# A change to a kernel

A Trainium2 kernel in Tile. Each change is traced through the code before it is run; then its result is given, and at the end why.

## The inputs

From the reference program:

~~~python
D_MODEL = 1024
BATCH = 1
SEQ = 1024
DEPTH = 1
DEC_BATCH = 8
DEC_SEQ = 8
PAST_LEN = 256
PAGE_SIZE = 128
RET_HEADS = 4
RET_DK = 128
RET_DV = 256
RET_QK = RET_HEADS * RET_DK
RET_V = RET_HEADS * RET_DV
RET_CHUNK = 128
ROPE_BASE = 10000.0
POOL_WINDOWS = (2, 4, 8, 16)
POOL_GROUPS = 4
POOL_GDIM = 128
POOL_WIDTH = POOL_GROUPS * POOL_GDIM
POOL_BUF = 15
NSA_HEADS = 8
NSA_KV_HEADS = 2
NSA_GROUP = NSA_HEADS // NSA_KV_HEADS
NSA_DH = 64
NSA_WIDTH = NSA_HEADS * NSA_DH
NSA_KV = NSA_KV_HEADS * NSA_DH
L_CMP = 32
L_SEL = 64
N_SEL = 16
WINDOW = 512
Q_BLOCK = 128
FORCE_SCORE = 1e4
N_BUCKETS = 32
MAX_DIST = 128
EPS = 1e-6
IN_SIZES = (RET_QK, RET_QK, RET_V, RET_V,
            POOL_WIDTH, POOL_WIDTH,
            NSA_WIDTH, NSA_KV, NSA_KV, NSA_KV, NSA_KV, NSA_KV, NSA_KV, 3 * NSA_HEADS, NSA_WIDTH,
            3 * D_MODEL)
D_IN = sum(IN_SIZES)
kernel_name = "hybrid_retention_pool_nsa_decoder_step"
~~~

The reference program's inputs, by name, type and shape:

~~~text
x_prompt: float32 [1, 1024, 1024]
x_sample: float32 [8, 8, 1024]
state_ret: float32 [1, 8, 4, 128, 256]
state_pool: float32 [1, 8, 15, 512]
cache_win: float32 [1, 8, 256, 2, 2, 64]
cache_cmp: float32 [1, 20, 128, 2, 2, 64]
cache_sel: float32 [1, 20, 128, 2, 2, 64]
page_table: int32 [8, 2]
norm_gain: float32 [1, 1024]
w_in: float32 [1, 1024, 8984]
w_pool: float32 [1, 4, 128, 128]
pool_scale: float32 [1, 512]
pe_cmp: float32 [1, 32, 2, 2, 64]
w_ck: float32 [1, 64, 64]
w_cv: float32 [1, 64, 64]
w_br_a: float32 [1, 1024, 1024]
w_br_b: float32 [1, 512, 1024]
w_br_c: float32 [1, 512, 1024]
w_out: float32 [1, 1024, 1024]
rel_bias: float32 [32, 8]
final_gain: float32 [1024]
~~~

## The kernel

This version passes the check below. Parts that the changes do not touch are left out, as marked.

~~~python
# ... lines 1 to 5 stand in the diff
from concourse import mybir
F32 = mybir.dt.float32
F16 = mybir.dt.float16
BF16 = mybir.dt.bfloat16
I32 = mybir.dt.int32
AF = mybir.ActivationFunctionType
ALU = mybir.AluOpType
PSUM = bass.MemoryType.PSUM
DRAM = bass.MemoryType.DRAM
P = 128
# ... lines 16 to 30 left out
C_RET = 0
C_RG = 2048
C_PU = 3072
C_PG = 3584
C_NQ = 4096
C_KV = 4608
C_NG = 5400
C_MG = 5912
# ... lines 39 to 43 left out
def shape_constants():
# ... lines 45 to 80 left out
    c["c_rv"] = rv.astype(f32)
    sm = np.zeros((64, 4), f32)
    sm[js, js // 8 % 4] = 1.0
    c["c_seq"] = sm
    pc = np.zeros((P, 4, 16), np.float64)
    for g, w in enumerate((2, 4, 8, 16)):
# ... lines 87 to 92 stand in the diff
        self.nc = tc.nc
        self.d = d
        self.ctx = ctx
        self.stage = stage
        self.n = 0
        self.post = None
    def nm(self, s):
        self.n += 1
        return f"{s}_{self.n}"
    def pool(self, es, name, bufs=1, space=None, side=None):
        kw = {"reuse_waits": "tile"}
        if space is not None:
            kw["space"] = space
        if side is not None:
            kw["side"] = side
        return es.enter_context(self.tc.tile_pool(name=name, bufs=bufs, **kw))
    def run(self):
        ctx = self.ctx
        right = ExitStack()
        self.setup(ctx)
        with ExitStack() as es:
            self.kvstore(es)
            with ExitStack() as e1:
                self.phase_kv(e1)
            rp = self.pool(right, "gate", side="right")
            self.ga = rp.tile([P, 8, 17, 2, 64], F16, name="ga")
            self.gc = rp.tile([P, 4, 17, 2, 64], F16, name="gc")
# ... lines 120 to 128 stand in the diff
                self.retention(es, self.pool(es, "rps", bufs=1, space=PSUM))
            self.gb = self.pool(right, "gbp", side="right").tile([P, 4, 17, 2, 64], F16, name="gb")
            with ExitStack() as es:
                ps = self.pool(es, "sps", bufs=1, space=PSUM)
                sp = self.pool(es, "smp", bufs=1)
                pool = self.pooling(es, ps)
                next(pool)
                self.sample_attention(sp, ps)
                next(pool, None)
        with ExitStack() as es:
            self.output(es, right)
        if self.post:
            self.post(self)
    def wsplit(self, hi, lo, raw):
        nc = self.nc
        nc.scalar.activation(hi, raw, AF.Copy, scale=WS)
        nc.vector.scalar_tensor_tensor(lo, raw, WS, hi, op0=ALU.mult, op1=ALU.subtract)
    def load_c(self, *srcs):
        nc = self.nc
        raw = self.wp.tile([P, 1024], F32, tag="raw", name=self.nm("raw"), bufs=3)
        o = 0
        for src in srcs:
            n = src.shape[0]
            nc.sync.dma_start(raw[:, o:o + n].rearrange("p (k c) -> p k c", c=P),
                              src.rearrange("(k p) c -> p k c", p=P))
            o += n
        hi = self.wp.tile([P, 8, P], F16, tag="whi", name=self.nm("whi"), bufs=3)
        lo = self.wp.tile([P, 8, P], F16, tag="wlo", name=self.nm("wlo"), bufs=3)
        self.wsplit(hi.rearrange("p k c -> p (k c)"), lo.rearrange("p k c -> p (k c)"), raw)
        return hi, lo
    def load_t(self, pool, cols, tag, bufs, out=None, spare=(), between=None):
        nc = self.nc
        n = sum(x[1] for x in cols)
        hi, lo = out or [pool.tile([P, 8, n], F16, tag=tag + x, name=self.nm(tag + x), bufs=bufs) for x in "hl"]
        w = self.d["w_in"][0]
        for k in range(8):
# ... lines 165 to 169 left out
                raw = self.wp.tile([P, 1024], F32, tag="raw", name=self.nm("raw"), bufs=3)
            o = 0
            for c0, m in cols:
                nc.sync.dma_start(raw[:, o:o + m], w[k * P:(k + 1) * P, c0:c0 + m])
                o += m
            self.wsplit(hi[:, k, :], lo[:, k, :], raw[:, :n])
        return hi, lo
    def proj_t(self, out, hi, lo, t, c0, n):
        nc = self.nc
        m = self.tm(t)
        if t == 8:
            return self.cols2(out, self.xh[:, :, 1024:NTOK], self.xl[:, :, 1024:NTOK], hi, lo, c0, n)
        for k in range(8):
            xh = self.xh[:, k, t * P:t * P + m]
            xl = self.xl[:, k, t * P:t * P + m]
            nc.tensor.matmul(out, xh, hi[:, k, c0:c0 + n], start=(k == 0), stop=False)
            nc.tensor.matmul(out, xh, lo[:, k, c0:c0 + n], start=False, stop=False)
            nc.tensor.matmul(out, xl, hi[:, k, c0:c0 + n], start=False, stop=(k == 7))
    def cols2(self, out, xh, xl, hi, lo, c0, n):
        nc = self.nc
        n2 = n // 2
        for k in range(8):
            for a, b, c in ((xh, hi, 0), (xh, lo, 1), (xl, hi, 2)):
                for s in range(2):
# ... lines 194 to 202 stand in the diff
            nc.tensor.matmul(out, hi[:, k, :], xl, start=False, stop=False)
            nc.tensor.matmul(out, lo[:, k, :], xh, start=False, stop=(k == 7))
    def evac(self, out, c0, ps, n, m):
        nc = self.nc
        if m == P:
            nc.scalar.activation(out[:, c0:c0 + n], ps[:, :n], AF.Copy, scale=IWS)
            return
        for s in range(2):
            nc.scalar.activation(out[:64, c0 + s * (n // 2):c0 + (s + 1) * (n // 2)], ps[s * 64:s * 64 + 64, :n // 2],
# ... lines 212 to 215 left out
    def setup(self, es):
# ... lines 217 to 222 left out
        self.ident = cp.tile([P, P], F32, name="ident")
# ... lines 224 to 229 left out
    def norm_tile(self, xp, ps, gain, t):
# ... lines 231 to 234 left out
        if t == 0:
# ... lines 236 to 238 left out
            nc.sync.dma_start(self.ident, d["c_ident"])
            nc.sync.dma_start(self.a4, d["c_a4"])
            nc.vector.tensor_copy(self.id16, self.ident)
# ... lines 242 to 255 left out
        for q in range(2):
            tp = ps.tile([P, 4, P], F32, tag="tk", name=self.nm("tp"), bufs=2)
            for k in range(4):
                kk = q * 4 + k
                nc.tensor.transpose(tp[:, k, :m], xs[:m, kk * P:(kk + 1) * P], self.ident[:m, :m])
            hi = self.xh[:, q * 4:q * 4 + 4, t * P:t * P + m]
            lo = self.xl[:, q * 4:q * 4 + 4, t * P:t * P + m]
            nc.scalar.copy(hi, tp[:, :, :m])
            nc.vector.tensor_tensor(lo, tp[:, :, :m], hi, op=ALU.subtract)
    def rsqrt(self, out, ss, scale):
        nc = self.nc
        m = out.shape[0]
        nc.vector.tensor_scalar(out, ss, scale, 1e-6, op0=ALU.mult, op1=ALU.add)
        nc.gpsimd.tensor_tensor(out, out, self.half[:m], op=ALU.pow)
    def kvstore(self, es):
# ... lines 271 to 274 left out
        self.vst = ac.tile([P, 8, 2, 2, 2, 64], F16, name="vst")
# ... lines 276 to 293 left out
    def bias_tables(self, bp, ps):
# ... lines 295 to 299 left out
        pt = ps.tile([P, 512], F32, tag="pj", name="btp", bufs=3)
        oh = []
        for s in range(4):
            oh.append(bp.tile([33, 512], F32, tag="oh", name=self.nm("oh"), bufs=4))
# ... lines 304 to 313 left out
        nc.vector.tensor_copy(self.idb, self.ident)
# ... lines 315 to 318 left out
        for c in range(4):
            tr = bp.tile([P, 2, 256], F32, tag="tr", name=self.nm("tr"), bufs=1)
            nc.sync.dma_start(tr, self.bt_ap(Y0 - 127 + 2 * c * NY, [[1, P], [NY, 2], [1, 256]]))
            nc.gpsimd.tensor_copy(self.tnear[:, 2 * c:2 * c + 2], tr[:, :, ::-1])
# ... lines 323 to 349 left out
        ps = self.pool(es, "kps", bufs=1, space=PSUM)
# ... lines 351 to 371 left out
    def cmp_prompt(self, kp, ps, cmt):
# ... lines 373 to 376 left out
        for g in range(2):
# ... lines 378 to 380 left out
            nc.scalar.copy(self.kcst[:, g, 0, :], kc)
            nc.vector.tensor_tensor(self.kcst[:, g, 1, :], kc, self.kcst[:, g, 0, :], op=ALU.subtract)
            vc = ps.tile([P, 64], F32, tag="kc", name=self.nm("vc"), bufs=2)
            nc.tensor.matmul(vc, cmr[gr].rearrange("p a c -> p (a c)"), self.wcvd[gr], start=True, stop=True)
            for r in range(4):
                rr = slice(r * 32, r * 32 + 32)
                nc.scalar.copy(self.vbd[rr, g, 0, r, :], vc[rr])
                nc.vector.tensor_tensor(self.vbd[rr, g, 1, r, :], vc[rr], self.vbd[rr, g, 0, r, :], op=ALU.subtract)
    def kv_tile(self, kp, bp, ps, kh, kl, cmt, t):
# ... lines 390 to 392 left out
        pa = ps.tile([P, 512], F32, tag="pj", name=self.nm("pj"), bufs=3)
        self.proj_t(pa, kh, kl, t, 0, 512)
        self.evac(kvz, 0, pa, 512, m)
        pb = ps.tile([P, 512], F32, tag="pj", name=self.nm("pj"), bufs=3)
# ... lines 397 to 413 left out
        for br in range(2):
# ... lines 415 to 420 left out
            nc.scalar.copy(khi, kin)
            nc.vector.tensor_tensor(klo, kin, khi, op=ALU.subtract)
# ... lines 423 to 433 left out
        if t < 8:
            for br in range(2):
                vin = kvz[:, 384 + 256 * br:512 + 256 * br].rearrange("p (g c) -> p g c", c=64)
                nc.scalar.copy(self.vst[:, t, br, :, 0], vin)
                nc.vector.tensor_tensor(self.vst[:, t, br, :, 1], vin, self.vst[:, t, br, :, 0], op=ALU.subtract)
        else:
            for br in range(2):
# ... lines 441 to 443 left out
                nc.scalar.copy(vt[:, :, 0], vin)
                nc.vector.tensor_tensor(vt[:, :, 1], vin, vt[:, :, 0], op=ALU.subtract)
# ... lines 446 to 471 left out
    def q_tile(self, kp, ps, qh, ql, t):
# ... lines 473 to 475 left out
        pq = ps.tile([P, 512], F32, tag="pj", name=self.nm("pj"), bufs=3)
        self.proj_t(pq, qh, ql, t, 0, 512)
        qs = kp.tile([P, 8, 2, 64], F16, tag="qs", name=self.nm("qs"))
        if t < 8:
            pqv = pq.rearrange("p (h c) -> p h c", c=64)
            nc.scalar.activation(qs[:, :, 0, :], pqv, AF.Copy, scale=IWS)
            nc.vector.scalar_tensor_tensor(qs[:, :, 1, :], pqv, IWS, qs[:, :, 0, :], op0=ALU.mult,
                                           op1=ALU.subtract)
        else:
# ... lines 485 to 487 left out
            nc.scalar.copy(qs[:64], qz[:, :, None, :].to_broadcast([64, 8, 2, 64]))
            qt = kp.tile([P, 8, 2, 64], F16, tag="qs", name=self.nm("qs"))
            nc.vector.tensor_tensor(qt[:64, :, 0, :], qz, qs[:64, :, 0, :], op=ALU.subtract)
# ... lines 491 to 493 left out
        if t < 8:
            nc.scalar.copy(self.qst[:, :, rows], tq)
            return
        for h in range(8):
            nc.tensor.transpose(tq[:64, h, 64:], qt[:64, h, 0], self.id16[:64, :64])
# ... lines 499 to 532 stand in the diff
            for hl in range(2):
                nc.tensor.matmul(s[:, h, :], self.qst[:, h, rows], self.kcst[:, h // 4, hl, :],
                                 start=(hl == 0), stop=(hl == 1))
# ... lines 536 to 541 stand in the diff
        nc.vector.tensor_tensor(sc, sc, st[:, 0, :, None].to_broadcast([P, 8, 32]), op=ALU.subtract)
# ... lines 543 to 554 stand in the diff
            og = o[:, 4 * g:4 * g + 4, :].rearrange("p h c -> p (h c)")
# ... lines 556 to 569 stand in the diff
        w0 = max(0, i - 4) * P
        nw = nk - w0
        near = min(2, i + 1) * P
        far_s, far_w = nk - near, nw - near
        nfs = -(-far_s // 512)
        s = sp.tile([P, 1664], F32, tag="S", name=self.nm("S"), bufs=3)
        st = sp.tile([P, 8], F32, tag="hst", name=self.nm("hst"), bufs=4)
        pn = ps.tile([P, 2, 256], F32, tag="s", name=self.nm("pn"), bufs=3)
        for br in range(2):
            for hl in range(2):
                nc.tensor.matmul(pn[:, br, :near], q, self.kst[:, br * 4 + g * 2 + hl, nk - near:nk],
                                 start=(hl == 0), stop=(hl == 1))
# ... lines 582 to 590 stand in the diff
            for hl in range(2):
                nc.tensor.matmul(pw[:, :far_w], q, self.kst[:, 4 + g * 2 + hl, w0:w0 + far_w],
                                 start=(hl == 0), stop=(hl == 1 and i < 4))
# ... lines 594 to 599 stand in the diff
            for hl in range(2):
                nc.tensor.matmul(pf[:, :n], q, self.kst[:, g * 2 + hl, 512 * c:512 * c + n], start=(hl == 0),
# ... lines 602 to 637 stand in the diff
        nc = self.nc
        gt = self.gate[:, i, 8:24].rearrange("p (b h) -> p b h", h=8)[:, :, 4 * g:4 * g + 4]
        self.norm_gates(l[:, 2], l[:, 0], l[:, 1], gt)
        ob = sp.tile([P, 2, 4, 64], F32, tag="ob", name=self.nm("ob"), bufs=1)
        f = l[:, 2].rearrange("p b h -> p (b h)")[:, :, None].to_broadcast([P, 8, 64])
        nc.vector.tensor_tensor(ob.rearrange("p b h c -> p (b h) c"), o.rearrange("p b h c -> p (b h) c"), f,
                                op=ALU.mult)
        nc.gpsimd.tensor_tensor(ob[:, 0], ob[:, 0], oc[:, 4 * g:4 * g + 4, :], op=ALU.add)
        nc.gpsimd.tensor_tensor(ob[:, 0], ob[:, 0], ob[:, 1], op=ALU.add)
# ... lines 647 to 656 stand in the diff
        f = dst.rearrange("p j s a c -> p j s (a c)").bitcast(F32)[:, js, cs, :]
        t = pool.tile([P, nj, ncs * 64], F32, tag="gtmp", name=self.nm("gtmp"))
        f = f.rearrange("p j s c -> p j (s c)")
        if isinstance(src, list):
            for a in range(nj):
                for q in range(2):
# ... lines 663 to 668 left out
        tv = t.rearrange("p j (s c) -> p j s c", c=64)
        nc.scalar.copy(dst[:, js, cs, 0, :], tv)
        nc.gpsimd.tensor_tensor(dst[:, js, cs, 1, :], tv, dst[:, js, cs, 0, :], op=ALU.subtract)
    def gcf(self):
        return self.gc.rearrange("p j s a c -> p j s (a c)").bitcast(F32)
    def gaf(self):
# ... lines 675 to 685 stand in the diff
                nc.scalar.copy(u[:, :n], pj[:, :n])
# ... lines 687 to 692 stand in the diff
        pt = d["page_table"]
        nc.sync.dma_start(ptab, bass.AP(tensor=pt.tensor, offset=pt.offset, ap=[[0, P], [1, 16]]))
        idx = sc.tile([P, 16], I32, name="idx")
        self.sidx = idx
        nc.gpsimd.iota(idx, pattern=[[0, 16]], base=0, channel_multiplier=1)
        nc.vector.scalar_tensor_tensor(idx, ptab, 128, idx, op0=ALU.mult, op1=ALU.add)
        yield
        self.tcs = tcs = sc.tile([P, 256], F32, name="tcs")
        self.tnw = tnw = sc.tile([P, 4, 64], F32, name="tnw")
        self.tcc = tcc = sc.tile([P, 4, 64], F32, name="tcc")
        nc.vector.memset(tnw, NEG)
        nc.vector.memset(tcc, NEG)
        tr = rp.tile([P, 272], F32, name="sbr", bufs=1)
        with nc.allow_non_contiguous_dma(reason="bias rows by head and token"):
            for b in range(2):
                pr = slice(b * 64, b * 64 + 64)
                nc.sync.dma_start(tr[pr, 0:256], self.bt_ap(Y0 + 1, [[NY, 8], [1, 8], [1, 256]]))
                nc.sync.dma_start(tr[pr, 256:264], self.bt_ap(Y0 - 7, [[NY, 8], [1, 8], [1, 8]]))
                for h in range(8):
                    pr2 = slice(b * 64 + h * 8, b * 64 + h * 8 + 8)
                    nc.sync.dma_start(tr[pr2, 264:272], self.bt_ap(Y0 + 1 + h * NY, [[1, 8], [32, 8]]))
                yield
        nc.vector.tensor_copy(tcs, tr[:, 0:256][:, ::-1])
        for b in range(2):
            pr = slice(b * 64, b * 64 + 64)
            for tt in range(4):
                c0 = (2 * tt + b) * 8
                nc.vector.tensor_copy(tnw[pr, tt, c0:c0 + 8], tr[pr, 256:264][:, ::-1])
                nc.vector.tensor_copy(tcc[pr, tt, c0:c0 + 8], tr[pr, 264:272][:, ::-1])
            yield
        cmts = rp.tile([P, 2, 64], F32, name="cmts", bufs=1)
        raws = {}
        for c in range(18):
# ... lines 726 to 736 left out
            yield
        self.kcs = kcs = sc.tile([P, 2, 64], F16, name="kcs")
        kch = sc.tile([P, 2, 64], F16, name="kch")
        self.vcs = vcs = sc.tile([64, 2, 2, 64], F16, name="vcs")
        for g in range(2):
# ... lines 742 to 744 left out
            nc.scalar.copy(kch[:, g], kc)
            nc.vector.tensor_copy(kcs[:64, g], kch[:64, g])
            nc.vector.tensor_tensor(kcs[64:, g], kc[64:], kch[64:, g], op=ALU.subtract)
            vc = ps.tile([64, 64], F32, tag="sa", name=self.nm("vc"), bufs=2)
            nc.tensor.matmul(vc, cmts[gr, 1, :], self.wcvd[gr], start=True, stop=True)
            nc.scalar.copy(vcs[:, g, 0, :], vc)
            nc.vector.tensor_tensor(vcs[:, g, 1, :], vc, vcs[:, g, 0, :], op=ALU.subtract)
            yield
# ... lines 753 to 756 left out
    def sample_attention(self, sp, ps):
# ... lines 758 to 762 left out
        for tt in range(4):
            raws = []
            for b in range(2):
# ... lines 766 to 770 left out
                raws.append(raw)
            vs = sp.tile([P, 2, 2, 2, 2, 2, 64], F16, tag="svs", name=self.nm("svs"))
            ks = sp.tile([P, 2, 2, 2, 256], F16, tag="sks", name=self.nm("sks"))
            for b in range(2):
                kd = sp.tile([P, 4, 2, 2, 64], F16, tag="skd", name=self.nm("skd"))
                vo = vs[:, b].rearrange("p q r g a c -> p (q r) g a c")
                for c0, o in ((0, kd), (128, vo)):
                    x = raws[b][:, :, :, c0:c0 + 128].rearrange("p q r (g c) -> p (q r) g c", c=64)
                    nc.scalar.copy(o[:, :, :, 0], x)
                    nc.vector.tensor_tensor(o[:, :, :, 1], x, o[:, :, :, 0], op=ALU.subtract)
# ... lines 781 to 784 left out
                o = ks[:, b].rearrange("p r g k -> p (r g k)")
                i = tk.rearrange("p a k -> p (a k)")
                if b:
                    nc.scalar.copy(o, i)
# ... lines 789 to 792 left out
            for br in range(3):
                for a, kr in ((0, slice(0, P)), (1, slice(0, 64))):
                    fl = dict(start=(a == 0), stop=(a == 1))
                    for b in range(2):
                        for g in range(2):
                            r = slice(32 * (2 * b + g), 32 * (2 * b + g) + 32)
                            q = self.qsts[kr, a, 2 * tt + b, 4 * g:4 * g + 4, :].rearrange("p h t -> p (h t)")
                            tp = (0, r.start)
                            if br < 2:
                                nc.tensor.matmul(s1[r, br, :], q, ks[kr, b, br, g], tile_position=tp, **fl)
                            kn = self.kns[kr, br * 2 + g] if br < 2 else kcs[kr, g]
                            nc.tensor.matmul(s2[r, br, :], q, kn, tile_position=tp, **fl)
# ... lines 805 to 826 left out
            ta = ps.tile([P, 4, P], F32, tag="st", name=self.nm("ta"), bufs=1)
            for c in range(4):
                nc.tensor.transpose(ta[:, c, :], s[:, c * P:(c + 1) * P], self.ident)
            tb = ps.tile([P, 2, P], F32, tag="st", name=self.nm("tb"), bufs=1)
            nc.tensor.transpose(tb[:, 0, :], s[:, 512:640], self.ident)
            nc.tensor.transpose(tb[:64, 1, :], s[:, 640:704], self.ident)
            ph = sp.tile([P, 6, P], F16, tag="sph", name=self.nm("sph"))
            pl = sp.tile([P, 6, P], F16, tag="spl", name=self.nm("spl"))
            for dst, src in ((slice(0, 4), ta), (slice(4, 5), tb[:, 0:1])):
                nc.scalar.copy(ph[:, dst], src)
                nc.vector.tensor_tensor(pl[:, dst], src, ph[:, dst], op=ALU.subtract)
            nc.scalar.copy(ph[:64, 5], tb[:64, 1])
            nc.vector.tensor_tensor(pl[:64, 5], tb[:64, 1], ph[:64, 5], op=ALU.subtract)
            o = ps.tile([P, 2, 64], F32, tag="sb", name=self.nm("so"), bufs=2)
            for b in range(2):
                for g in range(2):
                    r = slice(32 * (2 * b + g), 32 * (2 * b + g) + 32)
                    tp = (0, r.start)
                    rhs = [vs[:, b, c % 2, c // 2, g] for c in range(4)] + [self.vns[:, g], vcs[:, g]]
                    for c in range(6):
                        k = 64 if c == 5 else P
                        nc.tensor.matmul(o[r].rearrange("p a c -> p (a c)"), ph[:k, c, r],
                                         rhs[c].rearrange("p a c -> p (a c)"), start=(c == 0), stop=False,
                                         tile_position=tp)
                        nc.tensor.matmul(o[r, 0, :], pl[:k, c, r], rhs[c][:, 0, :], start=False, stop=(c == 5),
                                         tile_position=tp)
            oc = sp.tile([P, 2, 64], F32, tag="soc", name=self.nm("soc"))
            nc.vector.tensor_reduce(oc[:, 0, :], o.rearrange("p a c -> p c a"), axis=mybir.AxisListType.X, op=ALU.add)
            nc.vector.tensor_copy(oc[:, 1, :], oc[:, 0, :])
            to = ps.tile([P, 2, 8, 8], F32, tag="st", name=self.nm("sto"), bufs=1)
            nc.tensor.transpose(to.rearrange("p b h t -> p (b h t)"), oc.rearrange("p a c -> p (a c)"), self.ident)
            for b in range(2):
                c0 = (2 * tt + b) * 8
                for par in range(2):
                    pr = slice(par * 64, par * 64 + 64)
                    nc.vector.scalar_tensor_tensor(gt[pr, :, c0:c0 + 8], to[pr, b, par:8:2, :], 1.0 / 128,
                                                   self.gcf()[pr, :, 16, c0:c0 + 8], op0=ALU.mult, op1=ALU.mult)
        nc.scalar.copy(self.gc[:, :, 16, 0, :], gt)
        nc.vector.tensor_tensor(self.gc[:, :, 16, 1, :], gt, self.gc[:, :, 16, 0, :], op=ALU.subtract)
    def retention(self, es, ps):
# ... lines 867 to 892 left out
        load = lambda h: self.load_t(rw, [(C_RET + h * P, P), (512 + h * P, P), (1024 + h * 256, 256)], "rw", 2)
        w = {0: load(0)}
        steps = [(h, t) for h in range(4) for t in (0, 1, 2, 3, 8, 4, 5, 6, 7)]
        prep = self.sample_prep(rp, ps)
        live = []
        for n in range(len(steps) + NSTAGE):
            z = None
            if n < len(steps):
                h, t = steps[n]
                z = ps.tile([P, 512], F32, tag="pj", name=self.nm("z"), bufs=2)
                self.proj_t(z, *w[h], t, 0, 512)
                if t == 2 and h < 3:
                    w[h + 1] = load(h + 1)
            for x in reversed(live):
                next(x, None)
            if z is not None:
                live.append(self.ret_tile(rp, ps, h, t, z, env))
            if n:
                next(prep, None)
        self.early_gates(rp, ps)
        self.wpu = self.load_c(self.d["w_in"][0][:, C_PU:C_PU + P])
    def early_gates(self, sp, ps):
        nc = self.nc
        self.egd = self.dr.tile([N_EARLY, P, NTOK], F32, name="egd")
        for e in range(N_EARLY):
            hi, lo = self.load_c(self.d["w_in"][0][:, C_MG + e * P:C_MG + (e + 1) * P])
            for s0, n in KSEG:
                pj = ps.tile([P, 512], F32, tag="pj", name=self.nm("eg"), bufs=2)
                self.proj_c(pj[:, :n], hi, lo, s0, n)
                th = sp.tile([P, 384], F32, tag="th", name=self.nm("th"), bufs=1)
                nc.scalar.activation(th[:, :n], pj[:, :n], AF.Tanh, scale=1.0 / 128)
                nc.sync.dma_start(self.egd[e, :, s0:s0 + n], th[:, :n])
    def ret_tile(self, rp, ps, h, t, z, env):
# ... lines 926 to 940 left out
        if t < 8:
            nc.scalar.activation(vh, z[:, 256:], AF.Copy, scale=IWS)
            nc.vector.scalar_tensor_tensor(vl, z[:, 256:], IWS, vh, op0=ALU.mult, op1=ALU.subtract)
        else:
            v32 = rp.tile([64, 256], F32, tag="v32", name=self.nm("v32"), bufs=1)
            nc.scalar.activation(v32, z[64:, :256], AF.Copy, scale=IWS)
            nc.scalar.copy(vh[:64], v32)
            nc.vector.tensor_tensor(vl[:64], v32, vh[:64], op=ALU.subtract)
        tp = ps.tile([P, 2, P], F32, tag="tr", name=self.nm("rtp"), bufs=2)
        for a in range(2):
            nc.tensor.transpose(tp[:, a, :m], rot[:m, a], self.ident[:m, :m])
        qh = rp.tile([P, 2, P], F16, tag="qh", name=self.nm("qh"), bufs=3)
        ql = rp.tile([P, 2, P], F16, tag="ql", name=self.nm("ql"), bufs=3)
        nc.scalar.copy(qh[:, :, :m], tp[:, :, :m])
        nc.vector.tensor_tensor(ql[:, :, :m], tp[:, :, :m], qh[:, :, :m], op=ALU.subtract)
        kh = rp.tile([P, P], F16, tag="kh", name=self.nm("kh"), bufs=3)
        kl = rp.tile([P, P], F16, tag="kl", name=self.nm("kl"), bufs=3)
        s0 = [self.ret_load(rp, h, c) for c in range(4)] if t == 8 else None
        tail = rv[:m, k, 1, h:h + 1]
        nc.scalar.activation(kh[:m], rot[:m, 1], AF.Copy, scale=tail)
        nc.vector.scalar_tensor_tensor(kl[:m], rot[:m, 1], tail, kh[:m], op0=ALU.mult, op1=ALU.subtract)
        yield
        at = ps.tile([P, P], F32, tag="sa", name=self.nm("at"), bufs=2)
        self.mm3(at[:m, :m], (qh[:, 1, :m], ql[:, 1, :m]), (qh[:, 0, :m], ql[:, 0, :m]), True, True)
# ... lines 965 to 967 left out
        if t < 8:
            ah = rp.tile([P, P], F16, tag="ah", name=self.nm("ah"))
            al = rp.tile([P, P], F16, tag="al", name=self.nm("al"))
            nc.scalar.copy(ah, am)
            nc.vector.tensor_tensor(al, am, ah, op=ALU.subtract)
        else:
            ah, al = amp[:, 0], amp[:, 1]
            av = am[:64, :64].rearrange("p (f j t) -> p j f t", j=4, t=8)
            nc.scalar.copy(self.padded(ah), av)
            nc.vector.tensor_tensor(self.padded(al), av, self.padded(ah), op=ALU.subtract)
        sp = [self.ret_split(rp, x) for x in s0[:2]] if t == 8 else None
        yield
# ... lines 980 to 983 left out
        self.mm3(o, (ah, al), (vh[:m], vl[:m]), True, t == 0)
        if t < 8:
            if t:
                self.mm3(o, (qh[:, 0, :], ql[:, 0, :]), state[1:], False, True)
            self.rstate = self.ret_state(rp, ps, h, t, state, (kh, kl), (vh, vl), float(np.exp(128 * lg[h])))
        else:
            self.ret_sample(rp, ps, h, o, qm, qh, ql, (kh, kl), (vh, vl), seq16, float(np.exp(8 * lg[h])), s0, sp)
        st = rp.tile([P, 4], F32, tag="rst", name=self.nm("rst"), bufs=4)
        ob = rp.tile([P, 256], F32, tag="ob", name=self.nm("ob"), bufs=3)
        nc.scalar.activation(ob, o, AF.Square, accum_out=st[:, 0:1])
        nc.scalar.copy(ob, o)
# ... lines 995 to 997 left out
        yield
        self.ret_out(rp, ps, h, t, ob, st)
# ... lines 1000 to 1002 left out
    def ret_out(self, rp, ps, h, t, ob, st):
        nc = self.nc
        nc.vector.tensor_scalar(ob, ob, st[:, 2:3], None, op0=ALU.mult)
        to = ps.tile([P, 2, P], F32, tag="tr", name=self.nm("rto"), bufs=2)
        for a in range(2):
            nc.tensor.transpose(to[:, a], ob[:, a * P:(a + 1) * P], self.ident)
# ... lines 1009 to 1013 left out
    def mm3(self, out, lhs, rhs, start, stop):
        nc = self.nc
        nc.tensor.matmul(out, lhs[0], rhs[0], start=start, stop=False)
        nc.tensor.matmul(out, lhs[0], rhs[1], start=False, stop=False)
        nc.tensor.matmul(out, lhs[1], rhs[0], start=False, stop=stop)
    def ret_state(self, rp, ps, h, t, state, k, v, gd):
        nc = self.nc
        pu = ps.tile([P, 256], F32, tag="sb", name=self.nm("ru"), bufs=2)
        self.mm3(pu, k, v, True, True)
        s = rp.tile([P, 256], F32, tag="S", name=self.nm("S"))
        if state is None:
# ... lines 1025 to 1032 left out
        nc.scalar.copy(sh, s)
        nc.vector.tensor_tensor(sl, s, sh, op=ALU.subtract)
        return s, sh, sl
    def ret_load(self, rp, h, c):
        x = rp.tile([P, 2, 256], F32, tag="s0", name=self.nm("s0"), bufs=4)
        self.nc.sync.dma_start(x, self.d["state_ret"][0, 2 * c:2 * c + 2, h].rearrange("b k e -> k b e"))
        return x
    def ret_split(self, rp, x):
        xh = rp.tile([P, 2, 256], F16, tag="s0h", name=self.nm("s0h"))
        xl = rp.tile([P, 2, 256], F16, tag="s0l", name=self.nm("s0l"))
        self.nc.scalar.copy(xh, x)
        self.nc.vector.tensor_tensor(xl, x, xh, op=ALU.subtract)
        return xh, xl
    def ret_sample(self, rp, ps, h, o, qm, qh, ql, k, v, seq16, g8, states, split):
# ... lines 1047 to 1051 left out
        for f in range(2):
# ... lines 1053 to 1055 left out
            for i, (a, b) in enumerate(((0, 0), (1, 0), (0, 1))):
# ... lines 1057 to 1059 left out
                nc.scalar.copy(vm[ri], v[b][r])
            s0 = states[2 * f:2 * f + 2]
            pairs = split if f == 0 else [self.ret_split(rp, x) for x in s0]
# ... lines 1063 to 1067 left out
            for c in range(2):
                b0 = 4 * f + 2 * c
# ... lines 1070 to 1072 left out
                nc.vector.scalar_tensor_tensor(s0[c], s0[c], g8, pu, op0=ALU.mult, op1=ALU.add)
                nc.gpsimd.dma_start(d["o_ret_s"][0, b0:b0 + 2, h].rearrange("b k e -> k b e"), s0[c])
    def pooling(self, es, ps):
# ... lines 1076 to 1091 left out
        for q in range(5):
            if q < 4:
                dds[q] = self.pool_sums(q, wp, ps, pcnt, sb, op, os_)
            if q == 0:
                yield
# ... lines 1097 to 1100 left out
    def pool_sums(self, g, wp, ps, pcnt, sb, op, os_):
        nc, d = self.nc, self.d
        w = 2 << g
        hi, lo = self.load_c(d["w_in"][0][:, C_PU + g * P:C_PU + g * P + P]) if g else self.wpu
# ... lines 1105 to 1107 left out
        for s0, n in KSEG:
            pj = ps.tile([P, 512], F32, tag="pj", name=self.nm("pj"), bufs=2)
            self.proj_c(pj[:, :n], hi, lo, s0, n)
            m = min(n, 1024 - s0)
            nc.scalar.activation(ue[:, 16 + s0:16 + s0 + m], pj[:, :m], AF.Copy, scale=IWS)
            if m < n:
                nc.scalar.activation(us[:, :, 15:23], pj[:, m:n].rearrange("p (b t) -> p b t", t=8), AF.Copy,
                                     scale=IWS)
        tb = ps.tile([P, P], F32, tag="pl", name=self.nm("ptb"), bufs=1)
        nc.tensor.transpose(tb[:, :120], sb[:, g * P:(g + 1) * P], self.ident[:120, :120])
# ... lines 1118 to 1121 left out
        t1 = ps.tile([P, P], F32, tag="pl", name=self.nm("pt1"), bufs=1)
        nc.tensor.transpose(t1[:120], tl[:, :120], self.ident)
        nc.vector.tensor_copy(os_[:, g * P:(g + 1) * P], t1[:120])
        t2 = ps.tile([P, P], F32, tag="pl", name=self.nm("pt2"), bufs=1)
        nc.tensor.transpose(t2[:15], tl[:, 120:135], self.ident)
        nc.vector.tensor_copy(op[:, g * P:(g + 1) * P], t2[:15])
        cur, curs, sh = ue, us, 1
        while sh < w:
# ... lines 1130 to 1136 left out
        nc.vector.scalar_tensor_tensor(dd[:, 16:1024], cur[:, 32:1040], 1.0 / w, ue[:, 32:1040],
                                       op0=ALU.mult, op1=ALU.subtract)
        nc.vector.tensor_tensor(dd[:, 0:16], cur[:, 16:32], pcnt[:, g], op=ALU.mult)
        nc.vector.tensor_tensor(dd[:, 0:16], dd[:, 0:16], ue[:, 16:32], op=ALU.subtract)
        nc.vector.scalar_tensor_tensor(dd[:, 1024:].rearrange("p (b t) -> p b t", t=8), curs[:, :, 15:23], 1.0 / w,
                                       us[:, :, 15:23], op0=ALU.mult, op1=ALU.subtract)
        return dd
    def pool_gate(self, g, wp, ps, wpl, psc, dd):
        nc, d = self.nc, self.d
        hi, lo = self.load_c(d["w_in"][0][:, C_PG + g * P:C_PG + g * P + P])
        for s0, n in KSEG:
            pj = ps.tile([P, 512], F32, tag="pj", name=self.nm("pj"), bufs=2)
            self.proj_c(pj[:, :n], hi, lo, s0, n)
            th = wp.tile([P, 384], F32, tag="th", name=self.nm("th"), bufs=1)
            nc.scalar.activation(th[:, :n], pj[:, :n], AF.Tanh, scale=1.0 / 128)
            nc.vector.scalar_tensor_tensor(th[:, :n], th[:, :n], 1.0, pj[:, :n], op0=ALU.add, op1=ALU.mult)
            y = ps.tile([P, 384], F32, tag="pl", name=self.nm("y"), bufs=1)
            nc.tensor.matmul(y[:, :n], wpl[:, g], dd[:, s0:s0 + n], start=True, stop=True)
            nc.vector.scalar_tensor_tensor(th[:, :n], y[:, :n], psc[:, g:g + 1], th[:, :n],
                                           op0=ALU.mult, op1=ALU.mult)
            cs = slice(s0 // 64, (s0 + n) // 64)
            tv = th[:, :n].rearrange("p (s c) -> p s c", c=64)
            nc.scalar.copy(self.gb[:, g, cs, 0, :], tv)
            nc.vector.tensor_tensor(self.gb[:, g, cs, 1, :], tv, self.gb[:, g, cs, 0, :], op=ALU.subtract)
    def output(self, es, right):
        nc, d = self.nc, self.d
        mp = self.pool(es, "mrg")
        ps = self.pool(es, "ops", bufs=1, space=PSUM)
# ... lines 1165 to 1168 left out
        w = d["w_in"][0]
        with ExitStack() as e:
            wk = self.pool(e, "mwk", bufs=2)
            for j in range(8):
# ... lines 1173 to 1175 left out
                for br in range(3):
                    early = br == 0 and j < N_EARLY
                    if not early:
                        gh, gl = self.load_c(w[:, C_MG + br * 1024 + j * P:C_MG + br * 1024 + (j + 1) * P])
                    if br == 0:
                        wb = self.load_c(d["w_br_a"][0][:, cj])
                        src, ks = self.ga, range(0, 8)
                    elif br == 1:
                        wb = self.load_c(d["w_br_b"][0][:, cj], d["w_br_c"][0][:, cj])
                        src, ks = self.gb, range(0, 4)
                    else:
                        src, ks = self.gc, range(4, 8)
                    for si, (s0, n) in enumerate(KSEG):
                        sg = wk.tile([P, 384], F32, tag="sg", name=self.nm("sg"))
                        if early:
                            nc.sync.dma_start(sg[:, :n], self.egd[j, :, s0:s0 + n])
# ... lines 1192 to 1213 left out
            raw = self.wp.tile([P, 1024], F32, tag="raw", name=self.nm("raw"), bufs=3)
# ... lines 1215 to 1280 left out
    for name, shape in OUTS:
# ... lines 1282 to 1287 left out
~~~

## The check

Each version is built for the chip and then run in the instruction-level simulator with its race detector on. The run must end, and the outputs must be finite and agree with the reference within bounds. A version can fail by a data race, a semaphore race, a deadlock, NaN or inf, wrong values, a read of memory that it has not written, or a refusal by the build. The simulator fills memory that was never written with NaN and refuses most reads of bytes that still belong to an earlier tile. Tile gives a tile its slot at its first write; tiles of one tag take their slots in the order in which the code first writes them, while other ready work may be reordered; a deadlock over slots is found when the kernel is built.

## Change 1, to the kernel above

~~~diff
--- before.py
+++ after.py
@@ -1,5 +1,7 @@
 import math
+from collections import deque
 from contextlib import ExitStack
+from functools import partial
 import numpy as np
 import concourse.bass as bass
 import concourse.tile as tile
@@ -87,6 +89,26 @@
         pc[:, g, :] = 1.0 / np.minimum(np.arange(16) + 1, w)
     c["c_pcnt"] = pc.astype(f32)
     return c
+class Plan:
+    LAT = 0.25
+    def __init__(self):
+        self.free = {"pe": 0.0, "act": 0.0, "dve": 0.0}
+        self.slots = {}
+    def run(self, eng, ready, cost):
+        self.free[eng] = max(self.free[eng], ready + self.LAT) + cost
+        return self.free[eng]
+    def pe(self, columns):
+        self.free["pe"] += columns / 2400
+        return self.free["pe"]
+    def act(self, ready, n):
+        return self.run("act", ready, 0.1 + n * 0.00083)
+    def dve(self, ready, n):
+        return self.run("dve", ready, 0.07 + n * 0.00104)
+    def hold(self, tag, bufs, until):
+        self.slots.setdefault(tag, deque([0.0] * bufs)).append(until)
+        self.slots[tag].popleft()
+    def slot(self, tag):
+        return self.slots[tag][0] + self.LAT if tag in self.slots else 0.0
 class Kern:
     def __init__(self, ctx, tc, d, stage=99):
         self.tc = tc
@@ -120,9 +142,10 @@
             with ExitStack() as e1:
                 sp = self.pool(e1, "attw", bufs=2)
                 ps = self.pool(e1, "aps", bufs=1, space=PSUM)
-                self.silu_c(sp, self.gcf(), C_NG, 4, ps)
-                self.prompt_attention(sp, ps)
-                self.silu_c(sp, self.gaf(), C_RG, 8, ps)
+                for _ in self.silu_c(sp, self.gcf(), C_NG, 4, ps):
+                    pass
+                with self.tc.manual_schedule(engines={mybir.EngineType.PE}):
+                    self.prompt_attention(sp, ps, self.silu_c(sp, self.gaf(), C_RG, 8, ps))
         with ExitStack() as eo:
             self.smc = self.pool(eo, "smc")
             with ExitStack() as es:
@@ -194,9 +217,9 @@
                     cs = slice(c0 + s * n2, c0 + s * n2 + n2)
                     nc.tensor.matmul(out[s * 64:s * 64 + 64, :n2], a[:, k, :], b[:, k, cs],
                                      start=(k == 0 and c == 0), stop=(k == 7 and c == 2), tile_position=(0, s * 64))
-    def proj_c(self, out, hi, lo, s0, n):
-        nc = self.nc
-        for k in range(8):
+    def proj_c(self, out, hi, lo, s0, n, ks=range(8)):
+        nc = self.nc
+        for k in ks:
             xh = self.xh[:, k, s0:s0 + n]
             xl = self.xl[:, k, s0:s0 + n]
             nc.tensor.matmul(out, hi[:, k, :], xh, start=(k == 0), stop=False)
@@ -499,34 +522,42 @@
         for a, r in ((0, P), (1, 64)):
             nc.scalar.copy(self.qsts[:r, a].rearrange("p b h t -> p h b t"),
                            tq[:r, :, a * 64:a * 64 + 64].rearrange("p h (b t) -> p h b t", t=8))
-    def prompt_attention(self, sp, ps):
-        nc = self.nc
-        prev = out = None
-        for i in range(8):
-            for g in range(2):
-                for r in range(4):
-                    sc = self.head_scores(i, g, r, sp, ps)
-                    if prev:
-                        out = self.head_step(prev, out, sp, ps)
-                    if g == 0 and r == 0:
-                        oc = self.cmp_attention(i, sp, ps)
-                    prev = (i, g, r, sc, oc)
-        out = self.head_step(prev, out, sp, ps)
-        self.head_out(*out, sp, ps)
-    def head_step(self, prev, out, sp, ps):
-        i, g, r, sc, oc = prev
-        if r == 0:
-            self.o = ps.tile([P, 2, 4, 64], F32, tag="o", name=self.nm("o"))
-            self.l = sp.tile([P, 3, 2, 4], F32, tag="l", name=self.nm("l"), bufs=3)
-        self.head_values(i, g, r, sc, self.o, self.l, sp, ps)
-        if r == 1 and out:
-            self.head_out(*out, sp, ps)
-            out = None
-        if r == 3:
-            out = (i, g, self.head_norm(i, g, self.o, self.l, oc, sp))
-        return out
+    def prompt_attention(self, sp, ps, fill):
+        plan = self.plan = Plan()
+        heads = [(i, g, r) for i in range(8) for g in range(2) for r in range(4)]
+        self.todo_t, self.todo_v, self.todo_x = deque(), deque(), deque()
+        self.o_free, self.oc = 0.0, {}
+        self.done = self.outs = 0
+        nxt, scores = 0, None
+        while True:
+            now = plan.free["pe"]
+            if scores is None and nxt < len(heads) and nxt < self.done + 3:
+                scores = self.head_scores(*heads[nxt], sp, ps)
+                nxt += 1
+            wait = []
+            for q in (self.todo_v, self.todo_t, self.todo_x):
+                if q:
+                    t = max(q[0][0], plan.slot(q[0][1]))
+                    if t <= now:
+                        q.popleft()[2]()
+                        break
+                    wait.append(t)
+            else:
+                if scores is not None:
+                    if plan.slot("s") <= now:
+                        if next(scores, 0) == 0:
+                            scores = None
+                        continue
+                    wait.append(plan.slot("s"))
+                n = next(fill, None)
+                if n is not None:
+                    plan.pe(n)
+                elif wait:
+                    plan.free["pe"] = min(wait)
+                elif nxt == len(heads):
+                    break
     def cmp_attention(self, i, sp, ps):
-        nc = self.nc
+        nc, plan = self.nc, self.plan
         rows = slice(i * P, i * P + P)
         s = ps.tile([P, 8, 32], F32, tag="s", name=self.nm("sc"), bufs=3)
         for h in range(8):
@@ -536,6 +567,8 @@
         sc = sp.tile([P, 8, 32], F32, tag="sc", name=self.nm("sc"))
         r0 = 28 - 4 * i
         nc.vector.tensor_tensor(sc, s, self.tcmp[:, :, r0:r0 + 32], op=ALU.add)
+        d = plan.dve(plan.pe(512), 256)
+        plan.hold("s", 3, d)
         st = sp.tile([P, 4, 8], F32, tag="st", name=self.nm("st"))
         nc.vector.tensor_reduce(st[:, 0], sc, axis=mybir.AxisListType.X, op=ALU.max)
         nc.vector.tensor_scalar(st[:, 0], st[:, 0], CLAMP, None, op0=ALU.max)
@@ -543,12 +576,22 @@
         nc.scalar.activation(sc, sc, AF.Exp, bias=self.lnb, scale=0.125)
         nc.vector.tensor_reduce(st[:, 1], sc, axis=mybir.AxisListType.X, op=ALU.add)
         self.norm_gates(st[:, 3], st[:, 1], st[:, 2], self.gate[:, i, 0:8])
+        a = plan.act(plan.dve(d, 600), 256)
+        plan.dve(a, 400)
+        self.todo_x.append((a, "tr", partial(self.cmp_values, i, sc, st, sp, ps)))
+    def cmp_values(self, i, sc, st, sp, ps):
+        nc, plan = self.nc, self.plan
         tp = ps.tile([P, 2, P], F32, tag="tr", name=self.nm("tp"), bufs=2)
         for g in range(2):
             nc.tensor.transpose(tp[:, g, :], sc[:, 4 * g:4 * g + 4, :].rearrange("p h c -> p (h c)"), self.ident)
         pc = sp.tile([P, 2, 2, P], F16, tag="pc", name=self.nm("pc"))
         nc.scalar.copy(pc[:, 0], tp)
         nc.vector.tensor_tensor(pc[:, 1], tp, pc[:, 0], op=ALU.subtract)
+        d = plan.dve(plan.act(plan.pe(512), 256), 256)
+        plan.hold("tr", 2, d)
+        self.todo_x.append((d, "tr", partial(self.cmp_out, i, pc, st, sp, ps)))
+    def cmp_out(self, i, pc, st, sp, ps):
+        nc, plan = self.nc, self.plan
         o = ps.tile([P, 8, 64], F32, tag="tr", name=self.nm("oc"), bufs=2)
         for g in range(2):
             vb = self.vbd[:, g].rearrange("p a h c -> p a (h c)")
@@ -556,14 +599,15 @@
             self.mm3(og, (pc[:, 0, g], pc[:, 1, g]), (vb[:, 0], vb[:, 1]), True, True)
         oc = sp.tile([P, 8, 64], F32, tag="oc", name=self.nm("oc"), bufs=1)
         nc.vector.tensor_tensor(oc, o, st[:, 3, :, None].to_broadcast([P, 8, 64]), op=ALU.mult)
-        return oc
+        plan.hold("tr", 2, plan.dve(plan.pe(1536), 512))
+        self.oc[i] = oc
     def norm_gates(self, out, l, tmp, gate):
         nc = self.nc
         nc.vector.tensor_scalar(tmp, l, LMIN, None, op0=ALU.max)
         nc.vector.reciprocal(tmp, tmp)
         nc.vector.tensor_tensor(out, tmp, gate, op=ALU.mult)
     def head_scores(self, i, g, r, sp, ps):
-        nc = self.nc
+        nc, plan = self.nc, self.plan
         h = 4 * g + r
         q = self.qst[:, h, i * P:i * P + P]
         nk = (i + 1) * P
@@ -582,9 +626,13 @@
         tn = self.tnear[:, h, 256 - near:256]
         outs = (s[:, nk - near:nk], s[:, nk + nw - near:nk + nw])
         mcol = [0 if nfs == 0 else 2, 1 if far_w == 0 else 3]
+        e = plan.pe(4 * near)
         for br in range(2):
             nc.vector.tensor_tensor_reduce(out=outs[br], in0=pn[:, br, :near], in1=tn, scale=1.0, scalar=LOW,
                                            op0=ALU.add, op1=ALU.max, accum_out=st[:, mcol[br]:mcol[br] + 1])
+            d = plan.dve(e, near)
+        plan.hold("s", 3, d)
+        yield 1
         cf = self.cfar[:, h:h + 1]
         if far_w:
             pw = ps.tile([P, 512], F32, tag="s", name=self.nm("pw"), bufs=3)
@@ -594,6 +642,8 @@
             if i >= 4:
                 nc.tensor.matmul(pw[:, :P], self.idb, self.wmask, start=False, stop=True)
             self.far(s[:, nk:nk + far_w], pw[:, :far_w], cf, st[:, 3:4], st[:, 1:2])
+            plan.hold("s", 3, plan.dve(plan.pe(2 * far_w + (P if i >= 4 else 0)), far_w))
+            yield 1
         for c in range(nfs):
             n = min(512, far_s - 512 * c)
             pf = ps.tile([P, 512], F32, tag="s", name=self.nm("pf"), bufs=3)
@@ -602,36 +652,59 @@
                                  stop=(hl == 1))
             src, dst = (2, 4)[c], 0 if c == nfs - 1 else 4
             self.far(s[:, 512 * c:512 * c + n], pf[:, :n], cf, st[:, src:src + 1], st[:, dst:dst + 1])
+            plan.hold("s", 3, plan.dve(plan.pe(2 * n), n))
+            if c < nfs - 1:
+                yield 1
         nm = sp.tile([P, 2], F32, tag="nm", name=self.nm("nm"), bufs=4)
         nc.vector.tensor_scalar(nm, st[:, 0:2], -0.125, LN_PS, op0=ALU.mult, op1=ALU.add)
-        return s, nm
-    def head_values(self, i, g, r, sc, o, l, sp, ps):
-        nc = self.nc
-        s, nm = sc
-        nk = (i + 1) * P
-        w0 = max(0, i - 4) * P
-        nw = nk - w0
+        d = plan.dve(plan.free["dve"], 0)
+        if r == 0:
+            self.l = sp.tile([P, 3, 2, 4], F32, tag="l", name=self.nm("l"), bufs=4)
+        l = self.l
         segs = (s[:, 0:nk], s[:, nk:nk + nw])
+        ends = []
         for br in range(2):
             nc.scalar.activation(segs[br], segs[br], AF.Exp, bias=nm[:, br:br + 1], scale=0.125,
                                  accum_out=l[:, 0, br, r:r + 1])
+            ends.append(plan.act(d, segs[br].shape[1] + 100))
         kbs = [(0, kb) for kb in range(i + 1)] + [(1, w0 // P + kb) for kb in range(nw // P)]
-        nb = len(kbs)
-        for b0 in range(0, nb, 4):
-            n = min(4, nb - b0)
-            tp = ps.tile([P, 4, P], F32, tag="tr", name=self.nm("tp"), bufs=2)
-            for b in range(n):
-                nc.tensor.transpose(tp[:, b, :], s[:, (b0 + b) * P:(b0 + b + 1) * P], self.ident)
-            ph = sp.tile([P, 4, P], F16, tag="ph", name=self.nm("ph"), bufs=3)
-            pl = sp.tile([P, 4, P], F16, tag="pl", name=self.nm("pl"), bufs=3)
-            nc.scalar.copy(ph[:, :n], tp[:, :n])
-            nc.vector.tensor_tensor(pl[:, :n], tp[:, :n], ph[:, :n], op=ALU.subtract)
-            for b in range(n):
-                br, kb = kbs[b0 + b]
-                first = b0 + b in (0, i + 1)
-                last = b0 + b in (i, nb - 1)
-                v = self.vst[:, kb, br, g]
-                self.mm3(o[:, br, r, :], (ph[:, b, :], pl[:, b, :]), (v[:, 0], v[:, 1]), first, last)
+        for b0 in range(0, len(kbs), 4):
+            e = ends[kbs[min(b0 + 3, len(kbs) - 1)][0]]
+            self.todo_t.append((e, "tr", partial(self.head_turn, i, g, r, s, l, kbs, b0, sp, ps)))
+        if g == 0 and r == 0:
+            self.todo_x.append((0.0, "s", partial(self.cmp_attention, i, sp, ps)))
+    def head_turn(self, i, g, r, s, l, kbs, b0, sp, ps):
+        nc, plan = self.nc, self.plan
+        n = min(4, len(kbs) - b0)
+        tp = ps.tile([P, 4, P], F32, tag="tr", name=self.nm("tp"), bufs=2)
+        for b in range(n):
+            nc.tensor.transpose(tp[:, b, :], s[:, (b0 + b) * P:(b0 + b + 1) * P], self.ident)
+        ph = sp.tile([P, 4, P], F16, tag="ph", name=self.nm("ph"), bufs=3)
+        pl = sp.tile([P, 4, P], F16, tag="pl", name=self.nm("pl"), bufs=3)
+        nc.scalar.copy(ph[:, :n], tp[:, :n])
+        nc.vector.tensor_tensor(pl[:, :n], tp[:, :n], ph[:, :n], op=ALU.subtract)
+        d = plan.dve(plan.act(plan.pe(n * 256), n * P), n * P)
+        plan.hold("tr", 2, d)
+        if b0 + n == len(kbs):
+            self.done += 1
+        t = max(d, self.o_free) if r == 0 and b0 == 0 else d
+        self.todo_v.append((t, None, partial(self.head_mix, i, g, r, l, kbs, b0, n, ph, pl, sp, ps)))
+    def head_mix(self, i, g, r, l, kbs, b0, n, ph, pl, sp, ps):
+        if r == 0 and b0 == 0:
+            self.o = ps.tile([P, 2, 4, 64], F32, tag="o", name=self.nm("o"))
+        for b in range(n):
+            br, kb = kbs[b0 + b]
+            v = self.vst[:, kb, br, g]
+            self.mm3(self.o[:, br, r, :], (ph[:, b, :], pl[:, b, :]), (v[:, 0], v[:, 1]),
+                     b0 + b in (0, i + 1), b0 + b in (i, len(kbs) - 1))
+        e = self.plan.pe(n * 204)
+        if r == 3 and b0 + n == len(kbs):
+            while self.todo_x and (i not in self.oc or self.outs):
+                self.todo_x.popleft()[2]()
+            self.outs += 1
+            ob = self.head_norm(i, g, self.o, l, self.oc[i], sp)
+            self.o_free = self.plan.dve(e, 800)
+            self.todo_x.append((self.o_free + 1.5, "tr", partial(self.head_out, i, g, ob, sp, ps)))
     def far(self, out, in_, cf, m_in, m_out):
         self.nc.vector.tensor_scalar(out, in_, cf, m_in, op0=ALU.add, op1=ALU.max, accum_out=m_out)
     def head_norm(self, i, g, o, l, oc, sp):
@@ -647,10 +720,13 @@
         return ob
     def head_out(self, i, g, ob, sp, ps):
         nc = self.nc
+        self.outs -= 1
         tp = ps.tile([P, 2, P], F32, tag="tr", name=self.nm("to"), bufs=2)
         for jj in range(2):
             nc.tensor.transpose(tp[:, jj, :], ob[:, 0, 2 * jj:2 * jj + 2, :].rearrange("p h c -> p (h c)"), self.ident)
         self.gated(self.gc, slice(2 * g, 2 * g + 2), slice(2 * i, 2 * i + 2), tp, sp)
+        self.plan.hold("tr", 2, self.plan.dve(self.plan.pe(512), 256))
+        self.plan.act(self.plan.free["dve"], 256)
     def gated(self, dst, js, cs, src, pool):
         nc = self.nc
         nj, ncs = js.stop - js.start, cs.stop - cs.start
@@ -675,11 +751,18 @@
         return self.ga.rearrange("p j s a c -> p j s (a c)").bitcast(F32)
     def silu_c(self, sp, dst, c0, nj, ps):
         nc = self.nc
+        load = lambda j: self.load_c(self.d["w_in"][0][:, c0 + j * P:c0 + j * P + P])
+        nxt = load(0)
         for j in range(nj):
-            hi, lo = self.load_c(self.d["w_in"][0][:, c0 + j * P:c0 + j * P + P])
+            hi, lo = nxt
+            if j < nj - 1:
+                nxt = load(j + 1)
             for s0, n in KSEG:
                 pj = ps.tile([P, 512], F32, tag="pj", name=self.nm("pj"), bufs=2)
-                self.proj_c(pj[:, :n], hi, lo, s0, n)
+                for k in range(8):
+                    self.proj_c(pj[:, :n], hi, lo, s0, n, range(k, k + 1))
+                    if k < 7:
+                        yield 3 * n
                 th = sp.tile([P, 384], F32, tag="th", name=self.nm("th"), bufs=1)
                 nc.scalar.activation(th[:, :n], pj[:, :n], AF.Tanh, scale=1.0 / 128)
                 u = sp.tile([P, 384], F32, tag="tu", name=self.nm("tu"), bufs=1)
@@ -687,6 +770,7 @@
                 o = dst[:, j, s0 // 64:(s0 + n) // 64, :].rearrange("p s c -> p (s c)")
                 nc.gpsimd.tensor_tensor(o, th[:, :n], u[:, :n], op=ALU.mult)
                 nc.gpsimd.tensor_tensor(o, o, u[:, :n], op=ALU.add)
+                yield 3 * n
     def sample_prep(self, rp, ps):
         nc, d, sc = self.nc, self.d, self.smc
         ptab = rp.tile([P, 16], I32, name="ptab", bufs=1)
~~~

### Trace

1. The hunks in order.
 - Imports: `deque`, `partial`.
 - `Plan`: Python floats only, no instruction.
 - `run`: `silu_c` for `gc` is drained first; then `manual_schedule(engines={PE})` wraps attention, with the `ga` `silu_c` as filler.
 - `proj_c`: gains a `ks` range.
 - `prompt_attention`: a host loop over `todo_v`, `todo_t`, `todo_x`.
 - `cmp_attention`: split in three (tags `s`, `sc`, `st`, `tr`, `pc`, `oc`).
 - `head_scores`: a generator that now issues the Exp; `l` goes from bufs 3 to 4.
 - `head_values`: becomes `head_turn` (`tr`, `ph`, `pl`) and `head_mix` (`o`).
 - `head_out`: counter and plan calls.
 - `silu_c`: a generator with one-ahead weight loads (`raw`, `whi`, `wlo`, `pj`, `th`, `tu`).

2. PSUM banks. In `aps` the tags are `s` 3, `tr` 2, `pj` 2, and `o` at the pool default of 1. Each tile is at most 512 fp32, one bank (`o` is 2·4·64 = 512). The sum is 8, the eight banks that the Trainium skill's PSUM page gives. No count rises. In SBUF, `l` adds 24 fp32 = 96 bytes; that growth is small.

3. Names and arguments. The `partial` calls match their signatures: `head_turn(i,g,r,s,l,kbs,b0,sp,ps)`, `head_mix(i,g,r,l,kbs,b0,n,ph,pl,sp,ps)`, `cmp_values(i,sc,st,sp,ps)`, `cmp_out(i,pc,st,sp,ps)`. `w0`, `nw` and `nk` are set earlier in `head_scores`. The local `d` is a float there, while tensors come through `self.d`, so nothing is shadowed. `plan.slot(None)` gives 0.0.

4. Can the host loop spin or stop early? First trip: `scores` is head 0, queues empty, `slot("s")` 0, so `next(scores, 0)` returns 1 or 0. When nothing is ready, a filler piece advances `pe`, or `plan.free["pe"] = min(wait)`, and every entry of `wait` exceeds `now`. If `nxt < len(heads)` with `scores` None, then `nxt >= done + 3`, so turns are queued and `wait` is not empty. The break needs empty queues, no scores, an exhausted filler and `nxt == 64`. Thus every `head_out` and every `ga` segment is issued.

5. Tag `S`, three slots. Head n starts only if `nxt < self.done + 3`, so `done >= n-2` and heads 0..n-3 are turned. For n=3, head 0's last `head_turn` has issued its transposes, the last readers of that `S`. For n=63, heads 0..60 are turned. `todo_t` is FIFO, so the count names the right heads. Slot reuse is issued after its readers.

6. Tag `s`, three slots, with PE order fixed. Each `pn`, `pw`, `pf` gets its reader (`tensor_tensor_reduce` or `far`) before the next `yield`; `cmp_attention` reads its `s` tile in the same call. No `s` tile is left unread when another caller takes one. The same holds for `tr`: copy and subtract follow in `head_turn` and `cmp_values`, the multiply in `cmp_out`, `gated` in `head_out`.

7. Can turns outrun mixes, with `ph` and `pl` at 3? Turn k needs `plan.slot("tr") <= now`, where the slot is the older of the last two holds plus 0.25. With turns alone that is d(k-2)+0.25; a `cmp` or `head_out` tenant in between makes it no earlier. Mix k-2 has t = `max(d, self.o_free)`. `o_free` came from an earlier `plan.dve`, and `free["dve"]` only rises, so `o_free <= d` and t = d(k-2). `todo_v` is examined first, so mix k-2 is issued before turn k. Turn k reuses `ph` of turn k-3, whose mix is issued already. No cycle through `ph`.

8. Tag `o`, one slot. A new `o` appears at `r == 0 and b0 == 0`; `todo_v` is FIFO, and the previous group's last mix issues `head_norm`, the reader of `o`, in the same call. So the reader comes first in program order. Accumulation: i=0 has kbs (0,0),(1,0): b=0 is first and last, b=1 likewise. For i=7 there are 8+5 = 13 blocks; first at 0 and 8, last at 7 and 12. Groups in that bank run one after another, so a `start` clears has_written bits only of finished groups; data stays, as the PSUM page of the Trainium skill says.

9. Tag `ob`, one slot. `head_norm` writes `ob`; the earlier `ob` is read by `head_out`'s transposes, queued in `todo_x`. The line `while self.todo_x and (i not in self.oc or self.outs)` pops until `outs` is 0, which means that `head_out` is issued. The same loop makes `self.oc[i]` exist: `cmp_attention` of i was queued at the end of head (i,0,0), and each stage appends the next.

10. Tag `oc`, one slot: could `cmp_out(i)` be issued before `head_norm(i-1,1)`, the last reader of the old `oc`? Head n = (i,0,0) may finish its scores with (i-1,1,2) and (i-1,1,3) still unturned, so the question is real.
 - Normal route: `cmp_values` becomes ready at `a`, an ACT time after the Exps of heads ≤ n. Those turns have e ≤ a, need the same `tr` slot and are looked at first, so all are issued before `cmp_values`. `cmp_out` is ready at a later d than every one of those turns, and their mixes come off `todo_v` first. So `head_norm(i-1,1)` precedes `cmp_out(i)`.
 - Forced route: in `head_mix(i-1,1,3)` the loop stops at `outs == 0`. By step 7, once (i-1,1,1) is turned, the last mix of (i-1,0,3) is issued, so `head_out(i-1,0)` stands in `todo_x` ahead of `cmp_attention(i)`. The loop ends before it. In `head_mix(i,0,3)` the forced `cmp_out(i)` follows `head_norm(i-1,1)` by FIFO.

 Both routes close.

11. `l`, `st`, `sc`, `pc`, `nm`, `hst`. Scores lead turns by at most three heads and mixes lag turns by at most two turns, so few groups of `l` are live against 4 slots. `sc` and `st` of i are finished by `head_norm(i,0)`, long before i+2. `nm` and `hst` are used up inside the generator. All columns of `l[:,0]` are written by the `accum_out` of r = 0..3 before `head_norm`.

12. The filler. `pj` is opened at k=0 and closed at k=7 with `start=(k == 0)` and `stop=(k == 7)`; the other PE work between pieces goes to other tags, hence other banks, so no has_written bit in that bank is cleared. Readers of `pj` follow k=7 in the same resume. Weights: at j, `load(j+1)` takes the third of three `whi` slots at most, and the j-1 matmuls are issued. `gc` is read by `gated` only after its own `silu_c` is drained; `ga` is used later by retention.

13. PE in program order: steps 5 to 12 show that each tile's first write is issued after all accessors of the slot's former tile. The earliest unfinished instruction can therefore always go, whatever the other engines reorder, so no wait cycle forms. `manual_schedule` itself is not defined in the printed code; the verdict assumes that it keeps PE order.

14. Weighing: no fault is found. Semaphores stay Tile's, and the values come from the same arithmetic with the same per-head order. The riskiest new access is the single-slot `oc` write in `cmp_out`, closed by the priority of `todo_v` and `todo_t` over `todo_x` and the `self.outs` test. The remaining risk is a slot deadlock or a refusal of the scheduling call. The forecast is a pass.

Verdict before the run: it passes the check (chance of passing: 87 in 100).

### Result

The version passed the check.

## Why change 1 passed

A near version deadlocked:

~~~text
DeadlockException: Deadlock detected!
Tile whi_384_2952 (needed by I-2954, InstActivation from kernel.py::167) is waiting for a slot of tag 'whi' of pool 'wpipe' (bufs=3); all of that tag's slots are held by whi_219_2118, whi_283_2402, whi_345_2696.
Tile raw_573_3935 (needed by I-3936, InstDMACopy from kernel.py::175) is waiting for a slot of tag 'raw' of pool 'wpipe' (bufs=3); all of that tag's slots are held by raw_383_2950, raw_450_3296, raw_510_3605.
Tile ob_322_2592 (needed by I-2593, InstTensorTensor from kernel.py::715) is waiting for a slot of tag 'ob' of pool 'attw' (bufs=1); all of that tag's slots are held by ob_288_2428.
[cut]
~~~

From that version to this one:

~~~diff
--- before.py
+++ after.py
@@ -528,5 +528,5 @@
         self.todo_t, self.todo_v, self.todo_x = deque(), deque(), deque()
         self.o_free, self.oc = 0.0, {}
-        self.done = 0
+        self.done = self.outs = 0
         nxt, scores = 0, None
         while True:
@@ -700,6 +700,7 @@
         e = self.plan.pe(n * 204)
         if r == 3 and b0 + n == len(kbs):
-            while i not in self.oc:
+            while self.todo_x and (i not in self.oc or self.outs):
                 self.todo_x.popleft()[2]()
+            self.outs += 1
             ob = self.head_norm(i, g, self.o, l, self.oc[i], sp)
             self.o_free = self.plan.dve(e, 800)
@@ -720,4 +721,5 @@
     def head_out(self, i, g, ob, sp, ps):
         nc = self.nc
+        self.outs -= 1
         tp = ps.tile([P, 2, P], F32, tag="tr", name=self.nm("to"), bufs=2)
         for jj in range(2):
~~~

The easiest place to break is tag `ob` of pool `attw`, one slot. `head_norm` writes `ob`; the transposes in `head_out` read it, and `head_out` waits in `todo_x`, the queue examined last, until `self.o_free + 1.5`. The next group's last `head_mix` can come before it.

The passing version has `while self.todo_x and (i not in self.oc or self.outs)`: with an older output pending, it issues queued work until `head_out` has lowered `self.outs` to 0, then writes the new `ob`.

The near version waited only `while i not in self.oc`. Once `oc` exists, as in a tile's second group, that loop ends at once. The message shows the result: `ob_322_2592`, for an `InstTensorTensor`, waits for the slot held by `ob_288_2428`. The likely closure, as the message does not print the cycle: on PE, kept in code order, the old `head_out` stands behind the next `head_mix`, which needs the one `o` slot, and `o` is freed only by the blocked `head_norm`. The `whi` and `raw` waits are then likely filler loads stuck behind the same stalled PE stream.

The deciding rule comes from the code and the stated slot rule: with PE kept in code order, a one-slot tile's last reader, where it is on PE, must stand in PE order before PE work that depends on the next tile. The build stopped, so no program existed.

The trace in hindsight. The forecast was right. Step 9 decided it: it names `ob` as one slot, and the `self.outs` test as what puts `head_out` first, which is exactly what the near version lacked. Step 14 ranked `oc` as riskiest, though it cited the same test.

Recounted and holding: eight banks, 96 bytes for `l`, heads 0..60 turned at n=63, 13 blocks at i=7, and the two-turn lag of mixes.

Step 13 assumed that `manual_schedule` keeps PE order; its definition is not printed. Step 12's remark that retention uses `ga` rests on left-out lines, though `output` visibly reads it. The pass settles the doubt about slots in the build and about values in the simulator, not timing on a chip.

To carry over. When a change fixes one engine's order by hand and defers work into queues, check for every one-slot tag that the deferred last reader is issued before the next tile's writer on every path, forced pops included.
